# A change to a kernel

A Trainium2 kernel in raw Bass. Each change is traced through the code before it is run; then its result is given, and at the end why.

## The inputs

From the reference program:

~~~python
D_MODEL = 2048
BATCH = 1
SEQ = 256
DEPTH = 1
POOL_WINDOWS = (2, 4, 8, 16)
POOL_GROUPS = 4
POOL_WIDTH = D_MODEL // 2
POOL_GROUP_DIM = POOL_WIDTH // POOL_GROUPS
GLA_HEADS = 4
GLA_KEY_DIM = D_MODEL // 2
GLA_VALUE_DIM = D_MODEL
GLA_HEAD_K = GLA_KEY_DIM // GLA_HEADS
GLA_HEAD_V = GLA_VALUE_DIM // GLA_HEADS
GLA_GATE_RANK = 16
GLA_GATE_TAU = 16.0
GLA_CHUNK = 64
D_FF = -(-8 * D_MODEL // (3 * 256)) * 256
N_BRANCHES = 2
EPS = 1e-6
IN_SIZES = (POOL_WIDTH, GLA_KEY_DIM, GLA_KEY_DIM, GLA_VALUE_DIM, GLA_GATE_RANK, GLA_VALUE_DIM, N_BRANCHES * D_MODEL)
D_IN = sum(IN_SIZES)
DEPTH_2 = 2
MEM_TOKENS = 256
ROPE_THETA = 10000.0
Q_BLOCK = 128
MLA_HEADS = D_MODEL // 256
QK_NOPE_DIM = 128
QK_ROPE_DIM = 64
QK_HEAD_DIM = QK_NOPE_DIM + QK_ROPE_DIM
V_HEAD_DIM = 128
Q_LORA_RANK = D_MODEL // 4
KV_LORA_RANK = D_MODEL // 8
MLA_WIDTH = MLA_HEADS * V_HEAD_DIM
CONV_WIDTH = D_MODEL // 4
CONV_K = 3
MEM_HEADS = 4
MEM_HEAD_DIM = D_MODEL // 16
def setup_inputs(seed=0):
    out = dict(first_inputs(seed))
    for name, value in second_inputs(seed + 1).items():
        if name != "x":
            out[name + "_2"] = value
    return out
def setup_inputs(seed=0):
    import zlib
    import numpy as np
    out = dict(_drawn_inputs(seed))
    spreads = {}
    factors = {'b_branch_gates': 8.0,
     'q_norm_g_2': 8.0,
     'kv_norm_g_2': 8.0,
     'mem_norm_g_2': 8.0,
     'post_norm_g_2': 3.627}
    for name, (base, spread) in spreads.items():
        noise = np.random.default_rng([zlib.crc32(name.encode()), seed]).standard_normal(out[name].shape)
        drawn = base * np.exp(spread * noise) if base else spread * noise
        out[name] = __import__('jax').numpy.asarray(drawn.astype(out[name].dtype))
    for name, factor in factors.items():
        out[name] = (out[name] * factor).astype(out[name].dtype)
    return out
~~~

## The kernel

This version passes the check below. Parts that the changes do not touch are left out, as marked.

~~~python
from contextlib import ExitStack
import numpy as np
import concourse.bass as bass
from concourse import mybir
F32 = mybir.dt.float32
F32R = mybir.dt.float32r
I32 = mybir.dt.int32
ACT = mybir.ActivationFunctionType
ALU = mybir.AluOpType
AX = mybir.AxisListType
T = 256
DM = 2048
# ... lines 13 to 15 left out
NRAW, NSPLIT, AHEAD = 6, 4, 3
# ... lines 17 to 27 left out
def shape_constants():
    c = np.zeros((128, C_END), np.float32)
    c[:, C_ID:C_ID + 128] = np.eye(128, dtype=np.float32)
    for l, m in enumerate(LEVELS):
        for i in range(128):
            ref = (i // (2 * m)) * 2 * m + m - 1
            lo, hi = (ref + 1, i) if i > ref else (i + 1, ref)
            for o in ((l,) if l < 4 else (l, l + 4)):
                c[lo:hi + 1, C_M + o * 128 + i] = 1.0 / 16.0
# ... lines 37 to 45 left out
    for g, w in enumerate((2, 4, 8, 16)):
        for t in range(256):
            lo = max(t + 1 - w, 0)
            pm[lo:t + 1, g, t] = 1.0 / (t + 1 - lo)
# ... lines 50 to 79 left out
    def dve(self, fn, *waits, stage="dve_bg"):
        return self.put("vector", stage, fn, waits)
    def act(self, fn, *waits, stage="act_bg"):
        return self.put("scalar", stage, fn, waits)
# ... lines 84 to 87 left out
class Halves:
    def __init__(self, h, l):
        self.h, self.l, self.ready, self.read = h, l, {}, None
class Group:
    def __init__(self, act, cols, kts, per, fin, gain=None):
        self.act, self.cols, self.kts, self.per, self.fin, self.gain = act, cols, kts, per, fin, gain
        self.n = sum(w for _, w in cols)
        self.renews = ()
def turns(n):
    for _ in range(n):
        yield
def build(nc, a, cst, cpool, gains, out):
    with ExitStack() as ctx:
# ... lines 101 to 114 left out
        RA, RB, RC = 68, 100, 132
        def halves(name, nk, off_h, off_l):
            return Halves(at(name + "h", [128, nk, T], off_h, F32R), at(name + "l", [128, nk, T], off_l, F32R))
        pm = [ctx.enter_context(nc.psum_tensor(f"pm{i}", [128, 2, 512], F32)) for i in range(2)]
        pb = {i: ctx.enter_context(nc.psum_tensor(f"pb{i}", [128, 512], F32)) for i in (4, 5, 6, 7)}
# ... lines 120 to 122 left out
        done = {}
# ... lines 124 to 139 left out
        def pump():
            for g in list(gens):
# ... lines 142 to 155 left out
        def split(ps_view, dst, kt0, n, gname, gi, toks):
            if gname is None:
                h = q.act(lambda e: e.activation(dst.h[:, kt0:kt0 + n, :], ps_view, ACT.Copy), *toks, stage="act_h")
                return q.dve(lambda e: e.tensor_tensor(dst.l[:, kt0:kt0 + n, :], ps_view,
                                                       dst.h[:, kt0:kt0 + n, :].bitcast(F32), ALU.subtract),
                             h, stage="dve_l")
            for j in range(n):
                h = q.act(lambda e, j=j: e.activation(dst.h[:, kt0 + j, :], ps_view[:, j, :], ACT.Copy,
                                                      scale=gcol(gname, gi + j)), *toks, t_gain, stage="act_h")
            for j in range(n):
                l = q.dve(lambda e, j=j: e.scalar_tensor_tensor(
                    dst.l[:, kt0 + j, :], ps_view[:, j, :], gcol(gname, gi + j),
                    dst.h[:, kt0 + j, :].bitcast(F32), ALU.mult, ALU.subtract), h, t_gain, stage="dve_l")
            return l
        def transposes(src, toks, nft, dst, kt0, gname=None, gi=0, free=(), after=None, lead=2):
            pending = None
            yield from turns(lead)
            def evacuate(p):
                b, i, n, t = p
                view = pb[b][:, 0:n * T].rearrange("p (n t) -> p n t", t=T)
                l = split(view, dst, kt0 + i, n, gname, gi + i, (t, *free))
# ... lines 177 to 179 left out
            for i in range(0, nft, 2):
# ... lines 181 to 196 left out
                if after is not None:
                    after(t)
                yield
            evacuate(pending)
        def copy_transposed(src, toks, nft, dst, put, free=(), after=None):
            yield from turns(2)
            for i in range(0, nft, 2):
# ... lines 204 to 215 left out
                c = q.act(lambda e, i=i, n=n, view=view: e.activation(dst(i, n), view, ACT.Copy), t, *free)
# ... lines 217 to 220 left out
        def rstd(parts, n, toks, into):
            width = parts[1]
            s = parts[0]
# ... lines 224 to 243 left out
        def load(j):
            g, kts = slabs[j]
            r = raw[j % NRAW][:, 0:len(kts) * g.n].rearrange("p (k n) -> p k n", n=g.n)
            free = split_done[j - NRAW] if j >= NRAW else None
            o = 0
            for ap, w in g.cols:
                loads[j] = q.dma(f"d_w{j % NRAW}", r[:, :, o:o + w],
                                 ap[kts[0] * 128:(kts[-1] + 1) * 128, :].rearrange("(k p) n -> p k n", p=128), free)
                o += w
        def emit_split(j):
# ... lines 254 to 256 left out
            free = pe_done[j - NSPLIT] if j >= NSPLIT else None
            if g.gain is None:
                th = q.act(lambda e: e.activation(h[:, 0:n], r[:, 0:n], ACT.Copy), loads[j], free, stage="act_w")
                tl = q.dve(lambda e: e.tensor_tensor(l[:, 0:n], r[:, 0:n], h[:, 0:n].bitcast(F32), ALU.subtract),
                           th, stage="dve_w")
            else:
                for i, k in enumerate(kts):
                    s = slice(i * g.n, (i + 1) * g.n)
                    th = q.act(lambda e, s=s, k=k: e.activation(h[:, s], r[:, s], ACT.Copy, scale=gcol(g.gain, k)),
                               loads[j], free, t_gain, stage="act_w")
                for i, k in enumerate(kts):
                    s = slice(i * g.n, (i + 1) * g.n)
                    tl = q.dve(lambda e, s=s, k=k: e.scalar_tensor_tensor(
                        l[:, s], r[:, s], gcol(g.gain, k), h[:, s].bitcast(F32), ALU.mult, ALU.subtract),
                        th, t_gain, stage="dve_w")
# ... lines 272 to 274 left out
        def stream(groups):
# ... lines 276 to 285 left out
            for g in groups:
                until(lambda: pm_free[pair] is not None)
                acc, free = pm[pair], pm_free[pair]
                pm_free[pair] = None
                first, last = g.kts[0], g.kts[-1]
                for i in range(0, len(g.kts), g.per):
# ... lines 292 to 295 left out
                    for m, k in enumerate(kts):
                        until(lambda: k in g.act.ready)
                        def run(e, k=k, m=m, h=h, l=l):
                            s = slice(m * g.n, (m + 1) * g.n)
                            for half in range(2):
                                t = slice(half * 128, half * 128 + 128)
# ... lines 302 to 306 left out
                        tok = q.pe(run, split_done[n], g.act.ready[k], *free, stage="pe_w")
                        free = ()
# ... lines 309 to 311 left out
                g.act.read = tok
# ... lines 313 to 329 left out
        hT = halves("hT", 16, RA, RA + 16)
        rs1 = stat(2)
        ss1 = stat(8)
        def start():
            toks = []
            g = transposes(lambda ft, half: X0[:, half, ft * 128:(ft + 1) * 128], lambda ft: (t_x[ft // 4],), 16, hT, 0,
                           "mix_pre", lead=0, after=lambda t: done.update(x0T=t))
            for i, _ in enumerate(g):
# ... lines 338 to 350 left out
        paT = halves("paT", 8, RC + 32, RC + 40)
        def fin_p(c):
            def fin(acc, tok, free_now):
# ... lines 354 to 356 left out
                for half in range(2):
                    t = q.act(lambda e, half=half: e.activation(
                        p_tm[:, half, c * 512:(c + 1) * 512], acc[:, half, :], ACT.Copy, scale=rs1[:, half:half + 1]),
                        tok, done["rs1"])
                free_now(t)
                yield from turns(2)
                for i in range(2):
# ... lines 364 to 374 left out
                    t2 = q.dve(lambda e, ft0=ft0, b=b: e.tensor_copy(
# ... lines 376 to 382 left out
                    yield from turns(2)
                    t3 = q.pe(run2, t2, done["wp"])
# ... lines 385 to 388 left out
                    done["pool_pe"] = t3
# ... lines 390 to 393 left out
        laH = at("laH", [128, 2, 1024], RB, F32R)
# ... lines 395 to 399 left out
        def constants():
            done["pm"] = q.dma("d_pm", poolM[:, :, :, :].rearrange("p a g t -> p (a g t)"), cpool)
            yield from turns(4)
            done["wp"] = q.dma("d_wp", wpool[:, :, :], a["w_pool"][0].rearrange("g (c p) d -> p (g c) d", p=128))
            yield from turns(4)
# ... lines 405 to 409 left out
            yield from turns(4)
# ... lines 411 to 413 left out
        def fin_g(acc, tok, free_now):
            while "rs1" not in done:
                yield
            for half in range(2):
                t = q.act(lambda e, half=half: e.activation(glr[:, half, :], acc[:, half, 0:16], ACT.Copy,
                                                            scale=rs1[:, half:half + 1]), tok, done["rs1"])
            free_now(t)
            yield from turns(2)
# ... lines 422 to 431 left out
            yield from turns(2)
            tl = []
            for i in range(4):
# ... lines 435 to 441 left out
                lo = la[:, half, c * 512:(c + 1) * 512]
                t2 = q.dve(lambda e, lo=lo, b=b: e.tensor_scalar(lo, pb[b][:, :], 0.0, None, ALU.min), t1)
                tm = latmp[:, i, :]
                t3 = q.dve(lambda e, lo=lo, tm=tm, b=b: e.scalar_tensor_tensor(tm, lo, -2.0, pb[b][:, :],
                                                                               ALU.mult, ALU.add), t2)
                release(b, t3)
                yield
                t4 = q.act(lambda e, tm=tm: e.activation(tm, tm, ACT.Exp, scale=-1.0), t3)
                tl.append((lo, tm, t2, t4))
            yield
            ends = []
            for lo, tm, t2, t4 in tl:
                t5 = q.act(lambda e, tm=tm: e.activation(tm, tm, ACT.Ln, bias=1.0), t4)
                ends.append((lo, tm, t2, t5))
# ... lines 456 to 465 stand in the diff
        HV = [at(f"hv{h}", [128, 2, 512], RC + 8 * h) for h in range(4)]
        HQ = [at(f"hq{h}", [128, 2, T], RC + 8 * h + 4) for h in range(4)]
        HK = [at(f"hk{h}", [128, 2, T], RC + 8 * h + 6) for h in range(4)]
        oTp = [halves(f"oT{h}", 4, RC + 8 * h, RC + 8 * h + 4) for h in range(4)]
        class Heads:
            read = None
            ready = {}
            class part:
                def __init__(self, which):
                    self.which = which
                def __getitem__(self, i):
                    p, k, t = i
                    return (oTp[k // 4].h if self.which == "h" else oTp[k // 4].l)[p, k % 4, t]
# ... lines 479 to 496 left out
        def fin_qk(h):
            def fin(acc, tok, free_now):
# ... lines 499 to 502 left out
                for half in range(2):
                    t = q.act(lambda e, half=half: e.activation(S[:, half, :], acc[:, half, :], ACT.Copy,
                                                                scale=rs1[:, half:half + 1]), tok, done["rs1"], *f)
                free_now(t)
                w = (done["x0T"], done["x0sq"], done["pool_pe"])
# ... lines 508 to 511 left out
                yield from copy_transposed(lambda ft, half: S[:, half, ft * 128:(ft + 1) * 128], (t,), 4,
                                           lambda i, n: (HQ if i == 0 else HK)[h][:, :, :], put, free=w)
                ring4_free[s[0]] = (last[-1],)
            return fin
        def fin_v(h):
            def fin(acc, tok, free_now):
                for half in range(2):
                    t = q.act(lambda e, half=half: e.activation(HV[h][:, half, :], acc[:, half, :], ACT.Copy,
                                                                scale=rs1[:, half:half + 1]), tok, done["rs1"],
                              done["x0T"], done["x0sq"], done["pool_pe"])
# ... lines 522 to 542 left out
        def head(h):
# ... lines 544 to 550 left out
            def decay_exp(b, ft, half, lo, t1):
                ts = slice(half * 128, half * 128 + 128)
                t = q.act(lambda e: e.activation(E[:, ft, lo:lo + 4, ts],
# ... lines 554 to 557 left out
            for ft in range(2):
                for half in range(2):
                    c0 = h * 256 + ft * 128
                    for b, lo, o in ((4, 0, 0), (5, 4, 512 + 512 * half)):
                        def sums(e):
                            e.matmul(pb[b][:, :], laH[:, half, c0:c0 + 128], cM[:, o:o + 512], start=True, stop=False)
# ... lines 564 to 567 left out
                        pending = (b, ft, half, lo, t1)
# ... lines 569 to 580 left out
            yield from turns(2)
            while (b2 := acquire(6, 7)) is None:
                yield
            def levels(e, half, b):
                ts = slice(half * 128, half * 128 + 128)
# ... lines 586 to 590 left out
            def blocks(e):
                for half in range(2):
                    ts = slice(half * 128, half * 128 + 128)
# ... lines 594 to 610 left out
            tm = []
            for half in range(2):
                tm.append(q.dve(lambda e: e.tensor_tensor(TMP[:, half, :], pb[4 + half][:, 0:448], cMask[:, :], ALU.mult),
                                tl[half], done["cM"], done.get("tmp")))
                fr[4 + half] = (tm[half],)
            for l, m in enumerate(LEVELS):
                for half in range(2):
                    v = AT[:, half, :].rearrange("p (b s m) -> p b s m", s=2, m=m)[:, :, 1, :]
                    ta[half] = q.dve(lambda e: e.tensor_tensor(
                        v, v, TMP[:, half, l * 64:l * 64 + 64].rearrange("p (b m) -> p b m", m=m), ALU.add),
                        ta[half], tm[half])
# ... lines 622 to 624 left out
            yield from turns(2)
# ... lines 626 to 655 left out
            if h == 3:
                done["gla_end"] = to
            oT_h = oTp[h]
            oT_h.ready = {}
            lastt = []
            yield from transposes(lambda ft, half: R[:, half, ft * 128:(ft + 1) * 128], lambda ft: on, 4, oT_h, 0,
                                  "gla", 0, free=(to,), after=lastt.append)
            ring4_free[ri] = (lastt[-1],)
# ... lines 664 to 666 left out
        mixT = halves("mixT", 16, RB, RB + 16)
# ... lines 668 to 677 left out
        def biases():
            yield from turns(60)
# ... lines 680 to 683 left out
        def fin_gate(c, br):
# ... lines 685 to 687 left out
            def fin(acc, tok, free_now):
# ... lines 689 to 692 left out
                G = ring4[r]
                for half in range(2):
                    t = q.dve(lambda e, half=half: e.scalar_tensor_tensor(
                        G[:, half, :], acc[:, half, :], rs1[:, half:half + 1], BI[i][:, :], ALU.mult, ALU.add), tok, bt, *f)
                free_now(t)
                yield from turns(2)
                load_bias(n + 2, t)
                t = q.act(lambda e: e.activation(G[:, :, :], G[:, :, :], ACT.Sigmoid), t)
# ... lines 701 to 703 left out
        def fin_branch(c, br):
            def fin(acc, tok, free_now):
                while (c, br) not in gate_in:
                    yield
                r, tg = gate_in[c, br]
                G = ring4[r]
                t = q.dve(lambda e: e.tensor_tensor(G[:, :, :], acc[:, :, :], G[:, :, :], ALU.mult), tok, tg)
                free_now(t)
                if br == 0:
                    done["ga", c] = t
                    return
                yield
                r0, _ = gate_in[c, 0]
                G0 = ring4[r0]
                t = q.dve(lambda e: e.tensor_tensor(G0[:, :, :], G0[:, :, :], G[:, :, :], ALU.add), t, done["ga", c])
                ring4_free[r] = (t,)
# ... lines 720 to 726 stand in the diff
        X = at("X", [128, 2, DM], RC)
        WO = at("WO", [128, 2, DM], RC + 16)
        BC = at("BC", [128, DM], RC + 32)
        MEM = at("MEM", [128, 2, DM], RC + 40)
        memT = halves("memT", 16, RA, RA + 16)
        mkT = [at(f"mkT{l}", [128, 4, T], 200 + 8 * l) for l in range(2)]
        mv = [at(f"mv{l}", [128, 2, 512], 204 + 8 * l) for l in range(2)]
        x2T = halves("x2T", 16, RB, RB + 16)
        def fin_out(c, WOt, BCt, bct, ssq, tag, prior=()):
            def fin(acc, tok, free_now):
                w = []
                while not bct():
                    yield
                for half in range(2):
                    w.append(squares(acc[:, half, :], ssq[:, half * 4 + c:half * 4 + c + 1], tok))
                cs = slice(c * 512, (c + 1) * 512)
                for half in range(2):
                    t = q.dve(lambda e, half=half: e.tensor_tensor(WOt[:, half, cs], acc[:, half, :], BCt[:, cs], ALU.mult),
                              *w, bct(), *[p() for p in prior])
# ... lines 746 to 749 left out
        def residual(tag, WOt, Xt, ssq, xt, dstT, gname, sq_next, rs_next, free, out_dma=False):
# ... lines 751 to 756 left out
            def add(c):
                cs = slice(c * 512, (c + 1) * 512)
                for half in range(2):
                    txs[c, half] = q.dve(lambda e, half=half: e.scalar_tensor_tensor(
                        Xt[:, half, cs], WOt[:, half, cs], r[:, half:half + 1], Xt[:, half, cs], ALU.mult, ALU.add),
# ... lines 762 to 770 left out
            lastt = []
            add(0)
            for c in range(4):
                if c < 3:
                    add(c + 1)
                yield from transposes(lambda ft, half: Xt[:, half, (4 * c + ft) * 128:(4 * c + ft + 1) * 128],
                                      lambda ft: (txs[c, 0], txs[c, 1]), 4, dstT, 4 * c, gname, 4 * c, free=free(),
                                      after=lastt.append, lead=0)
# ... lines 779 to 782 left out
            done["xT", tag] = (lastt[-1], sq[-1])
# ... lines 784 to 786 left out
        def reload_x(w):
            for c in range(4):
                yield from turns(3)
                t = q.dma("d_x", X[:, :, c * 512:(c + 1) * 512], x_in[:, :, c * 512:(c + 1) * 512], *w)
            done["X"] = t
        def mem_prep():
            while ("mix", 3) not in done:
                yield
            yield from turns(8)
            w = (done["yb"], done["mix", 3])
            bcast("bc1", BC, a["norm_mix_post"], *w)
            m_in = a["mem_2"].rearrange("b (h p) d -> p (b h) d", p=128)
            tm = []
            for c in range(4):
# ... lines 801 to 807 stand in the diff
                                free=(hT.read,), lead=2):
                if i < 8:
                    half, c = i // 4, i % 4
                    sq.append(squares(MEM[:, half, c * 512:(c + 1) * 512], ssm[:, half * 4 + c:half * 4 + c + 1], tm[c]))
                i += 1
                yield
            done["rsm"] = rstd((ssm, DM), 4, sq, rsm)
        ssm, rsm = stat(8), stat(2)
        MST = [at(f"mst{i}", [128, 2, 512], 188 + 4 * i) for i in range(2)]
        def fin_mk(l):
            def fin(acc, tok, free_now):
                while "rsm" not in done:
                    yield
                S = MST[l]
                for half in range(2):
                    t = q.act(lambda e, half=half: e.activation(S[:, half, :], acc[:, half, :], ACT.Copy,
# ... lines 824 to 830 left out
        def fin_mv(l):
            def fin(acc, tok, free_now):
                while "rsm" not in done:
                    yield
                for half in range(2):
                    t = q.act(lambda e, half=half: e.activation(mv[l][:, half, :], acc[:, half, :], ACT.Copy,
# ... lines 837 to 844 left out
        fT = [halves("fT0", 12, RA, RA + 12), halves("fT1", 12, RC + 40, RC + 52)]
        BC2 = at("BC2", [128, DM], RA + 24)
# ... lines 847 to 868 left out
        def fin_fup(c, part, kt0):
            def fin(acc, tok, free_now):
# ... lines 871 to 879 left out
                lastt = []
                dst = fT[part % 2]
                if kt0 == 0:
                    dst.ready.clear()
                    dst.free = dst.read
                yield from transposes(lambda ft, half: S[:, half, ft * 128:(ft + 1) * 128], lambda ft: (t,), 4, dst, kt0,
                                      free=(dst.free, memT.read, done["xT", "wo1"][1]), after=lastt.append)
                fst_free[i] = (lastt[-1],)
            return fin
        def fin_down(part, c):
            def fin(acc, tok, free_now):
                cs = slice(c * 512, (c + 1) * 512)
                if part == 0:
                    t = q.act(lambda e: e.activation(facc[:, :, cs], acc[:, :, :], ACT.Copy), tok,
                              *done["xT", "wo1"])
                else:
                    t = q.dve(lambda e: e.tensor_tensor(facc[:, :, cs], acc[:, :, :], facc[:, :, cs], ALU.add),
                              tok, done["facc", c])
                free_now(t)
                done["facc", c] = t
                if part == 2 and c == 0:
                    bcast("bc2", BC2, a["norm_ffn_post"], memT.read, done["xT", "wo1"][1])
                if part == 3:
                    w = []
                    yield
                    for half in range(2):
                        w.append(squares(facc[:, half, cs], ssf[:, half * 4 + c:half * 4 + c + 1], t))
                    for half in range(2):
                        t = q.dve(lambda e, half=half: e.tensor_tensor(facc[:, half, cs], facc[:, half, cs], BC2[:, cs],
                                                                       ALU.mult), *w, done["bc2"])
                    done["ffn", c] = (t, w[-1])
                yield
# ... lines 912 to 919 stand in the diff
        vt = at("vt", [128, 2, 8, 128], RC + 36)
        gates = [at(f"gt{i}", [128, 2, 512], RC + 44 + 4 * i) for i in range(4)]
        S2 = [at(f"s2{i}", [128, 2, 512], RC + 60 + 4 * i) for i in range(2)]
        Pt = [at("P0", [128, 2, T], 4.5), at("P1", [128, 2, T], 6.5)]
        PTt = [at("PT0", [128, 2, T], 8.5), at("PT1", [128, 2, T], 216)]
        kpeT = at("kpeT", [128, T], 10.5)
        kpd = at("kpd", [128, 2, 128], 218)
        rope_o = at("rope_o", [128, 2, 128], 219)
        rtmp = [at(f"rt{i}", [128, 2, 2, 32], 220 + 0.5 * i) for i in range(4)]
        cosT = at("cosT", [128, 2, 32], 222)
        sinT = at("sinT", [128, 2, 32], 222.25)
        invf = at("invf", [128, 32], 222.5)
        WO2 = at("WO2", [128, 2, DM], RC + 16)
# ... lines 933 to 935 left out
        def rope_tables():
            while ("oT", 3) not in done:
                yield
            w = (done["gla_end"],)
# ... lines 940 to 959 left out
            step(lambda e: e.tensor_tensor(nl, n, nh, ALU.subtract))
# ... lines 961 to 984 left out
        def rope(src, dst, heads, toks, free):
# ... lines 986 to 993 left out
            t1 = q.dve(lambda e: e.tensor_tensor(v[1], x2, sb_, ALU.mult))
            q.dve(lambda e: e.tensor_tensor(v[2], x2, cb, ALU.mult))
            t2 = q.dve(lambda e: e.tensor_tensor(v[3], x1, sb_, ALU.mult))
            q.dve(lambda e: e.tensor_tensor(d1, v[0], v[1], ALU.subtract), t1, *free)
            t = q.dve(lambda e: e.tensor_tensor(d2, v[2], v[3], ALU.add), t2)
# ... lines 999 to 1002 left out
        def layer(l):
# ... lines 1004 to 1006 left out
            w_i = a["w_in_2"][l]
            w_q = a["w_uq_2"][l]
            w_kv = a["w_ukv_2"][l]
            w_o = a["w_o_2"][l]
            oq, okv, ogb, ogc, oxi, oqm, ogt = 0, 512, 832, 1344, 1856, 2368, 2880
# ... lines 1012 to 1018 left out
            def prior():
                return (done["prior", l],)
            def fin_ql(acc, tok, free_now):
# ... lines 1022 to 1025 left out
                for half in range(2):
                    t = q.act(lambda e, half=half: e.activation(S[:, half, :], acc[:, half, :], ACT.Copy,
                                                                scale=rs[:, half:half + 1]), tok, rs_tok(), *f, *prior())
# ... lines 1029 to 1032 left out
                lt = []
                yield from transposes(lambda ft, half: S[:, half, ft * 128:(ft + 1) * 128], lambda ft: (t,), 4, qlT, 0,
                                      f"q{l}", 0, free=prior(), after=lt.append)
                s2_free[i] = (lt[-1], w[-1])
            def fin_kv(acc, tok, free_now):
# ... lines 1038 to 1041 left out
                for half in range(2):
                    t = q.act(lambda e, half=half: e.activation(S[:, half, 0:320], acc[:, half, 0:320], ACT.Copy,
                                                                scale=rs[:, half:half + 1]), tok, rs_tok(), *f, *prior())
# ... lines 1045 to 1053 left out
                lt = []
                yield from transposes(lambda ft, half: S[:, half, ft * 128:(ft + 1) * 128], lambda ft: (t,), 2, kvT, 0,
                                      f"kv{l}", 0, free=prior(), after=lt.append)
                s2_free[i] = (lt[-1], w[-1], tr)
# ... lines 1058 to 1060 left out
                yield from copy_transposed(lambda ft, half: kpd[:, half, :], (tr,), 1,
                                           lambda i, n: kpeT[:, :].rearrange("p (o t) -> p o t", o=1), put,
                                           free=(done.get("att_end"),))
            def fin_qm(acc, tok, free_now):
# ... lines 1065 to 1068 left out
                for half in range(2):
                    t = q.act(lambda e, half=half: e.activation(S[:, half, :], acc[:, half, :], ACT.Copy,
                                                                scale=rs[:, half:half + 1]), tok, rs_tok(), *f, *prior())
                free_now(t)
                lt = []
                def put(ft, c, x):
                    ent["qm", ft] = c
                    lt.append(x)
                yield from copy_transposed(lambda ft, half: S[:, half, ft * 128:(ft + 1) * 128], (t,), 4,
                                           lambda i, n: qmT[:, i:i + n, :], put, free=prior())
                s2_free[i] = (lt[-1],)
                spawn(mem_heads())
            def fin_gt(g):
                def fin(acc, tok, free_now):
                    while not need_rs():
                        yield
                    for half in range(2):
                        t = q.act(lambda e, half=half: e.activation(gates[g][:, half, :], acc[:, half, :], ACT.Silu,
                                                                    scale=rs[:, half:half + 1]), tok, rs_tok(), *prior(),
                                  done.get(("gate_free", g)))
                    free_now(t)
                    ent["gate", g] = t
                    yield
                return fin
            def attend(lane, scores, keys, v, scale, gate_ap, gate_key, kt, extra):
# ... lines 1094 to 1097 left out
                P, PT = Pt[lane], PTt[lane]
                parts = scores
                def run(e):
                    for qh in range(2):
                        for n, (ql, kr) in enumerate(parts):
                            ins = e.matmul(pb[bank][:, qh * T:qh * T + T], ql(qh), kr, start=(n == 0),
                                           stop=(n == len(parts) - 1))
# ... lines 1105 to 1109 left out
                t2 = q.dve(lambda e: e.tensor_reduce(mx, sv, AX.X, ALU.max), t1, par_p[lane])
                t2 = q.dve(lambda e: e.tensor_scalar(nb, mx, -scale, None, ALU.mult), t2)
                yield
                for qh in range(2):
                    t3 = q.act(lambda e, qh=qh: e.activation(P[:, qh, :], pb[bank][:, qh * T:qh * T + T], ACT.Exp,
                                                             bias=nb[:, qh:qh + 1], scale=scale,
                                                             accum_out=ls[:, qh:qh + 1]), t2, par_p[lane], *extra)
                yield from turns(2)
# ... lines 1118 to 1126 left out
                t5 = q.pe(turn, t3, *bank_free[b], stage="pe_t")
                yield
                t6 = q.dve(lambda e: e.tensor_copy(PT[:, :, :], pb[b][:, :].rearrange("p (k t) -> p k t", k=2)), t5,
                           *extra)
                release(b, t6)
                yield from turns(2)
# ... lines 1133 to 1135 left out
                            ins = e.matmul(pb[bank][:, qh * 128:qh * 128 + 128], PT[:, kk, qh * 128:qh * 128 + 128], v(kk),
                                           start=(kk == 0), stop=(kk == 1))
                    return ins
                t7 = q.pe(pv, t6)
                while gate_key not in ent:
                    yield
                yield
                ys = P[:, :, 0:128]
                for qh in range(2):
                    t8 = q.dve(lambda e, qh=qh: e.scalar_tensor_tensor(
                        ys[:, qh, :], pb[bank][:, qh * 128:qh * 128 + 128], rl[:, qh:qh + 1], gate_ap[:, qh, :],
                        ALU.mult, ALU.mult), t7, t4, t5, ent[gate_key])
                release(bank, t8)
# ... lines 1149 to 1155 stand in the diff
                while ("mkT", l) not in done or ("mv", l) not in done:
                    yield
                def one(lane):
                    for h in (lane, lane + 2):
                        hs = slice(h * 128, h * 128 + 128)
                        e7, e8 = yield from attend(
                            lane, [(lambda qh, h=h: qmT[:, h, qh * 128:qh * 128 + 128], mkT[l][:, h, :])],
                            (ent["qm", h], done["mkT", l], done["mv", l]),
                            lambda kk, hs=hs: mv[l][:, kk, hs], 128.0 ** -0.5, gates[3][:, :, hs], ("gate", 3), 12 + h,
                            (done["gla_end"],))
                        ent["mem_end", lane] = e7
                        done["gate_free", 3] = e8
                    ent["mem", lane] = True
# ... lines 1169 to 1172 left out
            def fin_uq(j):
                def fin(acc, tok, free_now):
                    while "rsq" not in ent or done["ropeo_free"] is None or (s := take_s2()) is None:
                        yield
                    ropeo, done["ropeo_free"] = done["ropeo_free"], None
                    i, f = s
                    S = S2[i][:, :, 0:384]
                    for half in range(2):
                        t = q.act(lambda e, half=half: e.activation(S[:, half, :], acc[:, half, 0:384], ACT.Copy,
                                                                    scale=rsq[:, half:half + 1]), tok, ent["rsq"], *f)
                    free_now(t)
                    sv = S.rearrange("p a (h d) -> p a h d", h=2)
                    rv = rope_o[:, :, :].rearrange("p a (h d) -> p a h d", h=2)
                    tr = rope((sv[:, :, :, 128:160], sv[:, :, :, 160:192]), (rv[:, :, :, 0:32], rv[:, :, :, 32:64]), 2,
                              (t,), ropeo)
                    yield
                    lt = []
                    def put(ft, c, x):
                        ent["qT", 2 * j + ft] = c
                        lt.append(x)
                    yield from copy_transposed(lambda ft, half: S[:, half, ft * 192:ft * 192 + 128], (t,), 2,
                                               lambda i, n: qT[:, 2 * j:2 * j + 2, :], put, free=prior())
                    def put2(ft, c, x):
                        ent["qTr", j] = c
                        done["ropeo_free"] = (x,)
                    yield from copy_transposed(lambda ft, half: rope_o[:, half, :], (tr,), 1,
                                               lambda i, n: qTr[:, j:j + 1, :], put2, free=prior())
                    s2_free[i] = (lt[-1], tr)
                return fin
            def fin_ukv(j):
                def fin(acc, tok, free_now):
                    while "rskv" not in ent or (s := take_s2()) is None:
                        yield
                    while ("mem", 0) not in ent or ("mem", 1) not in ent:
                        yield
                    i, f = s
                    S = S2[i]
                    for half in range(2):
                        av = acc[:, half, :].rearrange("p (h d) -> p h d", h=2)
                        t = q.act(lambda e, half=half, av=av: e.activation(
                            S[:, half, 0:256].rearrange("p (h d) -> p h d", h=2), av[:, :, 0:128], ACT.Copy,
                            scale=rskv[:, half:half + 1]), tok, ent["rskv"], *f)
                        t2 = q.act(lambda e, half=half, av=av: e.activation(
                            vt[:, half, 2 * j:2 * j + 2, :], av[:, :, 128:256], ACT.Copy,
                            scale=rskv[:, half:half + 1]), *prior())
                    free_now(t2)
                    ent["v", j] = t2
                    lt = []
                    def put(ft, c, x):
                        ent["kT", 2 * j + ft] = c
                        lt.append(x)
                    yield
                    yield from copy_transposed(lambda ft, half: S[:, half, ft * 128:ft * 128 + 128], (t,), 2,
                                               lambda i, n: kT[:, 2 * j:2 * j + 2, :], put,
                                               free=(ent["mem_end", 0], ent["mem_end", 1], *prior()))
                    s2_free[i] = (lt[-1],)
                    ent["heads"] = 2 * j + 2
                    if j == 0:
                        spawn(heads(0))
                        spawn(heads(1))
                return fin
            def heads(lane):
                for h in range(lane, 8, 2):
                    while ent["heads"] <= h or "kpe" not in ent:
                        yield
                    hs = slice((h % 4) * 128, (h % 4) * 128 + 128)
                    r = slice(64 * (h % 2), 64 * (h % 2) + 64)
# ... lines 1240 to 1250 left out
            def fin_gc(acc, tok, free_now):
# ... lines 1252 to 1254 left out
                for half in range(2):
                    t = q.act(lambda e, half=half: e.activation(S2[i][:, half, :], acc[:, half, :], ACT.Copy,
# ... lines 1257 to 1260 left out
            def fin_xi(acc, tok, free_now):
# ... lines 1262 to 1272 left out
                lt, cp = [], []
                def put(ft, c, x):
                    lt.append(x)
                    cp.append(c)
                fr = (ent["mem_end", 0], ent["mem_end", 1])
                yield from copy_transposed(lambda ft, half: S[:, half, ft * 128:ft * 128 + 128], (t,), 4,
                                           lambda i, n: uT[:, i:i + n, :], put, free=fr)
                s2_free[i] = (lt[-1],)
# ... lines 1281 to 1290 left out
            def fin_gb(acc, tok, free_now):
# ... lines 1292 to 1301 left out
                    yield
                for i in range(0, 4, 2):
                    while (b := acquire(6, 7)) is None:
                        yield
                    def run(e, i=i, b=b):
                        for j in range(2):
                            for half in range(2):
                                ins = e.transpose(pb[b][:, j * T + half * 128:j * T + half * 128 + 128],
                                                  Gt[:, half, (i + j) * 128:(i + j) * 128 + 128], ident[:, :])
                        return ins
                    t1 = q.pe(run, t, *bank_free[b], stage="pe_t")
                    yield
                    cv = cT[:, i:i + 2, :]
# ... lines 1315 to 1321 stand in the diff
                    done["gate_free", 2] = t1
            out_l = l == 1
            sso = stat(8)
            def fin_o(c):
                inner = fin_out(c, WO2, BC3, lambda: done.get(("bco", l)), sso, f"lay{l}",
                                prior=(lambda: ent["att", 0], lambda: ent["att", 1]))
                def fin(acc, tok, free_now):
                    if c == 0:
                        bcast(("bco", l), BC3, a["post_norm_g_2"][l:l + 1, :], ent["att", 0], ent["att", 1])
                    yield from inner(acc, tok, free_now)
                return fin
            def G(act, w, c0, n, fin, kts, per=2):
                return Group(act, [(w[:, c0:c0 + n], n)], kts, per, fin)
# ... lines 1335 to 1347 stand in the diff
        lanes = [[stat(2) for _ in range(4)] for _ in range(2)]
        def stat2(lane):
            return lanes[lane]
        rs4, ss4 = stat(2), stat(8)
        k16 = list(range(16))
        def G(act, w, c0, n, fin, kts=k16, per=2, gain=None):
            return Group(act, [(w[:, c0:c0 + n], n)], kts, per, fin, gain)
        groups = [G(hT, w_in, o_p + 512 * c, 512, fin_p(c)) for c in range(2)]
        groups.append(G(hT, w_in, o_g, 16, fin_g, per=16))
        for h in range(4):
            groups.append(Group(hT, [(w_in[:, o_q + 256 * h:o_q + 256 * h + 256], 256),
                                     (w_in[:, o_k + 256 * h:o_k + 256 * h + 256], 256)], k16, 2, fin_qk(h)))
            groups.append(G(hT, w_in, o_v + 512 * h, 512, fin_v(h)))
            groups.append(G(hT, w_in, o_r + 512 * h, 512, fin_r(h)))
        w_a, w_b = a["w_branch_a"][0], a["w_branch_b"][0]
        for c in range(4):
            groups.append(G(hT, w_in, o_gl + 512 * c, 512, fin_gate(c, 0)))
            groups.append(G(hT, w_in, o_gl + 2048 + 512 * c, 512, fin_gate(c, 1)))
            groups.append(G(paT, w_a, 512 * c, 512, fin_branch(c, 0), list(range(8))))
            groups.append(G(oT, w_b, 512 * c, 512, fin_branch(c, 1)))
# ... lines 1368 to 1376 left out
        for c in range(4):
            groups.append(G(mixT, w_out, 512 * c, 512,
# ... lines 1379 to 1381 left out
        def out_fin(acc, tok, free_now):
            spawn(residual("wo1", WO, X, ssw, lambda: done["X"], x2T, "ffn_pre", ss2, rs2, lambda: (mixT.read,)))
            yield from f1(acc, tok, free_now)
        last_out.fin = out_fin
        for l in range(2):
            groups.append(G(memT, a["w_mk_2"][l], 0, 512, fin_mk(l), gain=f"mem{l}"))
            groups.append(G(memT, a["w_mv_2"][l], 0, 512, fin_mv(l), gain=f"mem{l}"))
        wg, wu, wd = a["w_ffn_gate"][0], a["w_ffn_up"][0], a["w_ffn_down"][0]
        parts = [(0, 3), (3, 3), (6, 3), (9, 2)]
        def gate_up(part):
            c0, n = parts[part]
            return [g for i in range(n) for g in (
                G(x2T, wg, 512 * (c0 + i), 512, fin_fgate(c0 + i)),
                G(x2T, wu, 512 * (c0 + i), 512, fin_fup(c0 + i, part, 4 * i)))]
        def down(part):
            c0, n = parts[part]
            rows = wd[c0 * 512:(c0 + n) * 512, :]
            return [G(fT[part % 2], rows, 512 * c, 512, fin_down(part, c), list(range(4 * n))) for c in range(4)]
# ... lines 1400 to 1402 left out
        def ffn_fin(acc, tok, free_now):
            spawn(residual("ffn", facc, X, ssf, lambda: None, xT3, "pre0", ss3, rs3, lambda: (x2T.read,)))
            yield from f2(acc, tok, free_now)
            done["prior", 0] = tok
# ... lines 1407 to 1411 left out
        def l0_fin(acc, tok, free_now):
            spawn(residual("lay0", WO2, X, sso0, lambda: None, xT3, "pre1", ss4, rs4, lambda: (xT3.read,)))
            yield from f3(acc, tok, free_now)
            done["prior", 0] = done["prior", 1] = tok
        last_l0.fin = l0_fin
        last_l0.renews = (xT3, yT, qlT, kvT)
# ... lines 1418 to 1428 left out
        def _(sync):
# ... lines 1430 to 1461 left out
~~~

## The check

Each version is built for the chip and then run in the instruction-level simulator with its race detector on. The run must end, and the outputs must be finite and agree with the reference within bounds. A version can fail by a data race, a semaphore race, a deadlock, NaN or inf, wrong values, a read of memory that it has not written, or a refusal by the build. The simulator fills memory that was never written with NaN and refuses most reads of bytes that still belong to an earlier tile.

## Change 1, to the kernel above

~~~diff
--- before.py
+++ after.py
@@ -456,10 +456,19 @@
             yield
             while 7 not in paT.ready:
                 yield
+            yield from turns(2)
+            parts = []
             for i, (lo, tm, t2, t5) in enumerate(ends):
-                half, cs = i // 2, slice((i % 2) * 512, (i % 2) * 512 + 512)
-                t6 = q.dve(lambda e, lo=lo, tm=tm: e.tensor_tensor(lo, lo, tm, ALU.subtract), t2, t5)
-                t7 = q.act(lambda e: e.activation(laH[:, half, cs], lo, ACT.Copy), t6, done["pool_pe"])
+                parts.append((lo, i // 2, slice((i % 2) * 512, (i % 2) * 512 + 512), q.dve(
+                    lambda e: e.tensor_tensor(lo, lo, tm, ALU.subtract), t2, t5)))
+                yield
+            yield from turns(2)
+            th = []
+            for lo, half, cs, t6 in parts:
+                th.append(q.act(lambda e: e.activation(laH[:, half, cs], lo, ACT.Copy), t6, done["pool_pe"]))
+                yield
+            yield from turns(2)
+            for (lo, half, cs, _), t7 in zip(parts, th):
                 t8 = q.dve(lambda e: e.tensor_tensor(laL[:, half, cs], lo, laH[:, half, cs].bitcast(F32), ALU.subtract), t7)
                 yield
             done["la"] = t8
@@ -720,7 +729,7 @@
                 lastt = []
                 yield
                 yield from transposes(lambda ft, half: G0[:, half, ft * 128:(ft + 1) * 128], lambda ft: (t,), 4, mixT,
-                                      4 * c, free=(done["gla_end"],), after=lastt.append)
+                                      4 * c, free=(done["gla_end"],), after=lastt.append, lead=3)
                 ring4_free[r0] = (lastt[-1],)
                 done["mix", c] = lastt[-1]
             return fin
@@ -801,7 +810,7 @@
                 yield from turns(3)
                 tm.append(q.dma(f"d_m{c}", MEM[:, :, c * 512:(c + 1) * 512], m_in[:, :, c * 512:(c + 1) * 512], *w))
             spawn(reload_x(w))
-            yield
+            yield from turns(6)
             sq = []
             i = 0
             for _ in transposes(lambda ft, half: MEM[:, half, ft * 128:(ft + 1) * 128], lambda ft: (tm[ft // 4],), 16, memT, 0,
@@ -912,8 +921,8 @@
             return fin
         xT3 = halves("xT3", 16, RB, RB + 16)
         yT = halves("yT", 16, RA, RA + 16)
-        qlT = halves("qlT", 4, RA, RA + 16)
-        kvT = halves("kvT", 2, RA + 4, RA + 20)
+        qlT = halves("qlT", 4, RA + 8, RA + 24)
+        kvT = halves("kvT", 2, RA + 6, RA + 22)
         qT = at("qT", [128, 8, T], RC + 16)
         qTr = at("qTr", [128, 4, T], RC + 24)
         kT = at("kT", [128, 8, T], RC + 28)
@@ -1149,7 +1158,7 @@
                 yield
                 lt = []
                 yield from transposes(lambda ft, half: ys[:, half, :], lambda ft: (t8,), 1, yT, kt,
-                                      free=(qlT.read, kvT.read), after=lt.append)
+                                      free=(kvT.read if kt in (6, 7) else None,), after=lt.append)
                 par_p[lane] = lt[-1]
                 return t7, t8
             def mem_heads():
@@ -1315,7 +1324,7 @@
                     t2 = q.dve(lambda e, cv=cv, b=b: e.tensor_tensor(
                         cv, pb[b][:, :].rearrange("p (n t) -> p n t", t=T), cv, ALU.mult), t1, ent["conv"])
                     release(b, t2)
-                    th = q.act(lambda e, cv=cv, i=i: e.activation(yT.h[:, 8 + i:10 + i, :], cv, ACT.Copy), t2, *prior())
+                    th = q.act(lambda e, cv=cv, i=i: e.activation(yT.h[:, 8 + i:10 + i, :], cv, ACT.Copy), t2, qlT.read, *prior())
                     tl = q.dve(lambda e, cv=cv, i=i: e.tensor_tensor(
                         yT.l[:, 8 + i:10 + i, :], cv, yT.h[:, 8 + i:10 + i, :].bitcast(F32), ALU.subtract), th)
                     yT.ready[8 + i] = yT.ready[9 + i] = tl
@@ -1335,13 +1344,13 @@
             k16 = list(range(16))
             gs = [G(xT3, w_i, oq, 512, fin_ql, k16), G(xT3, w_i, okv, 320, fin_kv, k16),
                   G(xT3, w_i, oqm, 512, fin_qm, k16), G(xT3, w_i, ogt + 1536, 512, fin_gt(3), k16)]
-            gs += [G(qlT, w_q, 384 * j, 384, fin_uq(j), list(range(4))) for j in range(4)]
-            gs += [G(xT3, w_i, ogt, 512, fin_gt(0), k16)]
-            gs += [G(kvT, w_kv, 512 * j, 512, fin_ukv(j), [0, 1]) for j in range(4)]
-            gs += [G(xT3, w_i, ogt + 512, 512, fin_gt(1), k16), G(xT3, w_i, ogt + 1024, 512, fin_gt(2), k16),
-                   G(xT3, w_i, ogc, 512, fin_gc, k16), G(xT3, w_i, oxi, 512, fin_xi, k16),
+            uq = [G(qlT, w_q, 384 * j, 384, fin_uq(j), list(range(4))) for j in range(4)]
+            ukv = [G(kvT, w_kv, 512 * j, 512, fin_ukv(j), [0, 1]) for j in range(4)]
+            gt = [G(xT3, w_i, ogt + 512 * j, 512, fin_gt(j), k16) for j in range(3)]
+            gs += [uq[0], gt[0], uq[1], ukv[0], gt[1], uq[2], ukv[1], gt[2], uq[3], ukv[2],
+                   G(xT3, w_i, ogc, 512, fin_gc, k16), ukv[3], G(xT3, w_i, oxi, 512, fin_xi, k16),
                    G(xT3, w_i, ogb, 512, fin_gb, k16)]
-            ko = [12, 13, 14, 15, 0, 1, 2, 3, 4, 5, 6, 7, 8, 9, 10, 11]
+            ko = [12, 13, 14, 15, 0, 1, 2, 3, 4, 5, 8, 9, 10, 11, 6, 7]
             gs += [G(yT, w_o, 512 * c, 512, fin_o(c), ko) for c in range(4)]
             return gs, sso
         qmT = at("qmT", [128, 4, T], RC + 28)
~~~

### Trace

1. Inventory, in diff order.
 - fin_g tail: one loop over `ends` becomes three loops (DVE subtract, ACT copy to laH, DVE residue to laL). It touches la, latmp, laH, laL and done["la"].
 - fin_branch: `lead=3` on the mixT transposes.
 - mem_prep: `turns(6)` replaces one yield.
 - qlT moves to h RA+8, l RA+24; kvT moves to h RA+6, l RA+22.
 - attend: the yT write keeps only `kvT.read`, and only for kt 6 and 7.
 - fin_gb: the ACT write of yT 8..11 gains `qlT.read`.
 - layer(): uq, ukv and gt groups are interleaved; `ko` puts 6 and 7 last.

2. fin_g. The new lambdas capture lo, tm, half and cs without defaults. Could a deferred call see the last value? The unchanged head code runs `for half in range(2): tm.append(q.dve(lambda e: ... TMP[:, half, :] ...` with no yield and no default, and passes. A deferred call would make both trips use half=1. Each new put is also followed by a yield before rebinding. Trip 0 gives half 0, cs 0:512; trip 1 half 0, 512:1024; trip 3 half 1, 512:1024, as before.

3. Waits in fin_g. The subtract keeps `t2, t5`; the copy keeps `t6, done["pool_pe"]`; the residue waits t7, which is behind t6. `parts` now lives across yields, but it is a fresh local of fin_g. `done["pool_pe"]` is read after `while 7 not in paT.ready`, so it is still the final pool token. `done["la"] = t8` is the fourth residue; VectorE is strict FIFO and that t8 waits the fourth ACT copy, so all eight writes lie behind it. latmp's last reader is the DVE subtract in the diff, which is issued no earlier than before.

4. fin_branch `lead=3` adds a turn and changes no wait. In mem_prep, `free=(hT.read,)` is evaluated five turns later. mem_prep starts after ("mix", 3), when the last hT group (gate c=3) has been streamed, so hT.read is already final. The tm and sq indices are unchanged. Both close on unchanged tokens.

5. Layout. One k tile is 256*4 = 1 KiB. yT.h is RA..RA+16, yT.l RA+16..RA+32. qlT.h RA+8..12 is yT.h 8..11; qlT.l RA+24..28 is yT.l 8..11. kvT.h RA+6..8 is yT.h 6,7; kvT.l RA+22..24 is yT.l 6,7. qlT and kvT are disjoint. Heads write kt 0..7, conv 8..11, memory heads 12..15.

6. Heads 0..5 and memory heads drop both waits. Their bytes no longer meet qlT or kvT. Older users of those bytes are fT0 or, in layer 1, yT as read by layer 0's output matmuls. The ACT write still waits its transpose t on TensorE, issued after those readers; the Trainium skill's TensorE page states matmuls complete in program order. That closes it.

7. Heads 6 and 7: is kvT.read the last reader's token when evaluated? Head 6 passes `while ent["heads"] <= h` only when ent["heads"] is 8, set in fin_ukv(3). The stream sets `g.act.read = tok` for ukv[3] before that fin has work to do. The token is final.

8. conv: fin_gb belongs to the last group before the output, after uq[3]. `qlT.read` is thus uq[3]'s token. th waits it, and tl, which writes yT.l 8..11, waits th. The two slices i=0 and i=2 cover 8..11, exactly qlT's span.

9. qlT.l now lies over BC2 (RA+24..RA+32, 8 KiB). BC2 is read by DVE in fin_down part 3, its last column after the matmul token that becomes done["prior", 0]. So prior() alone does not cover that last read. Does anything? qlT is produced from xT3 tiles 0..15; tiles 12..15 come from X, which residual("ffn") forms from facc column 3 after the BC2 multiply. The chain is DVE multiply, DVE add, PE transpose, xT3, PE group ql, ACT S copy, PE transpose, ACT qlT.h, DVE qlT.l. Ordered. Before the move qlT.l lay in fT0.l, read only by PE.

10. Layer 1 reuse. qlT and kvT writes carry `free=prior()`, the token of the last layer 0 output group. That group reads every yT tile, 6 and 7 now last, so its final token still covers kt 6..11. `last_l0.renews` still names all four halves.

11. Group order: uq0, gt0, uq1, ukv0, gt1, uq2, ukv1, gt2, uq3, ukv2, gc, ukv3, xi, gb. Head 0 needs qT 0 from uq0; heads 2,3 come at ukv1 after uq1; heads 4,5 at ukv2 after uq2; heads 6,7 at ukv3 after uq3. In each case at least one group lies between uq[j] and ukv[j]. Whether heads() polls ent["qT", h] or indexes it directly is left out; a direct index would need fin_uq(j) traced first. For j=0, gt0 gives eight weight steps between. fin_uq(1) cannot even start before put2 of fin_uq(0) restores ropeo_free.

12. Gates: heads 0..3 need gate 0, traced before ukv0; gate 1 precedes ukv1. `while gate_key not in ent` polls anyway. Gate 2 is used by the late conv part. fin_gt in layer 1 finds gate_free tokens already set in layer 0.

13. S2 slots: two. fin_ukv takes one, then waits for both memory lanes; memory heads take no S2 slot and need gate 3 and mk/mv, all earlier. fin_gc may hold one until xi, leaving one for ukv3. take_s2 and part of fin_xi are left out, so nothing is concluded from them. kT over qmT (RC+28) still waits mem_end 0 and 1.

14. Overlap of uq with heads: uq[j] writes qT 2j,2j+1 and qTr j, distinct from tiles running heads read. P, PT and lane statistics are used by heads only after both memory lanes finish. rope_o (219..220) and rtmp (220..222) miss PT1 (216..218).

15. `ko`: 16 distinct entries, weight pairs (8,9), (10,11), (6,7) are contiguous, as `ap[kts[0]*128:(kts[-1]+1)*128]` requires. The fin needs ent["att", lane]: tile readiness for heads 6 and 7 comes from the closing `evacuate(pending)`, with no yield before attend returns. How the lines after it store "att" is left out.

16. Weighing: no printed line shows a fault. The riskiest new access is the qlT.l write over BC2, closed by the chain through xT3; next is yT 8..11 over qlT, closed by `t2, qlT.read, *prior()`. The remaining doubt is the unseen wait for qT in heads() and the S2 handover. The forecast is a pass.

Verdict before the run: it passes the check (chance of passing: 80 in 100).

### Result

The version passed the check.

## Why change 1 passed

A near version read memory that it had not written, or went out of bounds:

~~~text
RuntimeError: Attempt to read data for sbuf tensor qlTh_151 (id: 100) accessed memory that's potentially conflicting with
  - yTh_149 (line 104, 
~~~

From that version to this one:

~~~diff
--- before.py
+++ after.py
@@ -922,6 +922,6 @@
         xT3 = halves("xT3", 16, RB, RB + 16)
         yT = halves("yT", 16, RA, RA + 16)
-        qlT = halves("qlT", 4, RA, RA + 16)
-        kvT = halves("kvT", 2, RA + 4, RA + 20)
+        qlT = halves("qlT", 4, RA + 8, RA + 24)
+        kvT = halves("kvT", 2, RA + 6, RA + 22)
         qT = at("qT", [128, 8, T], RC + 16)
         qTr = at("qTr", [128, 4, T], RC + 24)
@@ -1159,5 +1159,5 @@
                 lt = []
                 yield from transposes(lambda ft, half: ys[:, half, :], lambda ft: (t8,), 1, yT, kt,
-                                      free=(qlT.read, kvT.read), after=lt.append)
+                                      free=(kvT.read if kt in (6, 7) else None,), after=lt.append)
                 par_p[lane] = lt[-1]
                 return t7, t8
@@ -1325,5 +1325,5 @@
                         cv, pb[b][:, :].rearrange("p (n t) -> p n t", t=T), cv, ALU.mult), t1, ent["conv"])
                     release(b, t2)
-                    th = q.act(lambda e, cv=cv, i=i: e.activation(yT.h[:, 8 + i:10 + i, :], cv, ACT.Copy), t2, *prior())
+                    th = q.act(lambda e, cv=cv, i=i: e.activation(yT.h[:, 8 + i:10 + i, :], cv, ACT.Copy), t2, qlT.read, *prior())
                     tl = q.dve(lambda e, cv=cv, i=i: e.tensor_tensor(
                         yT.l[:, 8 + i:10 + i, :], cv, yT.h[:, 8 + i:10 + i, :].bitcast(F32), ALU.subtract), th)
~~~

The danger is storage shared by `yT`, `qlT` and `kvT` while the query and key groups are interleaved with the heads. `fin_ukv(0)` spawns `heads(0)` and `heads(1)`, yet `uq[2]` and `uq[3]` come later in `gs` and still read all four `qlT` tiles.

In the near version `qlT.h` starts at RA, under `yT.h` tiles 0 to 3. Its wait `free=(qlT.read, kvT.read)` takes whatever token exists when the head is traced. For a head traced before `uq[3]` is streamed, that is an earlier reader's token, since `g.act.read = tok` is set group by group. The message, a read of `qlTh_151` conflicting with `yTh_149`, fits this. The pair is likely an early head's `yT.h` write and a later `uq` read; the tile is not named.

At `RA + 8, RA + 24`, `qlT` lies under `yT` tiles 8 to 11, written only by the convolution part. `fin_gb` belongs to the last input group, so its added `qlT.read` is the token of `uq[3]`. `kvT` lies under tiles 6 and 7. Heads 6 and 7 pass `while ent["heads"] <= h` only once it is 8, set in `fin_ukv(3)`, so `kvT.read if kt in (6, 7)` is the final reader. Heads 0 to 5 touch neither buffer. The deciding rule comes from the code: a recorded read token protects bytes only if a wait on it shows their last reader complete, as that reader's own token does, or, where that reader is TensorE's, the token of a later matmul or transpose on TensorE.

On a chip. No chip run of this version is shown, and a pass in the simulator leaves that open.

The trace in hindsight. The forecast was right. Steps 5, 7 and 8 decided it: the tile map, and the proof that `kvT.read` and `qlT.read` are final when evaluated.

Step 6 is false in "Older users of those bytes are fT0 or, in layer 1, yT": memory heads write `yT.l` tiles 12 to 15 at RA+28 to RA+32, inside `BC2` (RA+24 to RA+32), which VectorE reads. The chain through `xT3` in step 9 covers these writes too.

Steps 11, 13 and 15 left open the wait for `qT`, the `S2` handover and the storing of `"att"`, all in left-out lines. The pass settles them for the simulator only. The trace never stated that the old placement would break under the new group order, which is what the near version shows.

To carry over. When groups that read a shared buffer are interleaved with the work that overwrites it, check for each overlapped tile that the read token is already the last reader's when the writer is traced, and recount the overlap after any move.
